# A change to a kernel

A Trainium2 kernel in raw Bass. Each change is traced through the code before it is run; then its result is given, and at the end why.

## The inputs

From the reference program:

~~~python
D_MODEL = 1024
BATCH = 1
SEQ = 256
DEPTH = 1
MEM_LEN = 256
ATT_HEADS = 8
ATT_HEAD_DIM = 64
ATT_WIDTH = ATT_HEADS * ATT_HEAD_DIM
MOBA_BLOCK = 256
MOBA_TOPK = 3
QUERY_CHUNK = 32
REL_BUCKETS = 32
REL_MAX_DIST = 128
CONV_WIDTH = D_MODEL // 2
CONV_K = 3
XATT_HEADS = 4
XATT_HEAD_DIM = 128
XATT_WIDTH = XATT_HEADS * XATT_HEAD_DIM
N_BRANCH = 3
N_EXPERTS = 32
TOP_K = 4
D_EXPERT = D_MODEL
SWIGLU_LIMIT = 7.0
SWIGLU_ALPHA = 1.702
ROUTE_BLOCK = 128
EPS = 1e-5
NEG = -1e30
IN_COLS = 3 * ATT_WIDTH + 3 * CONV_WIDTH + XATT_WIDTH + N_BRANCH * D_MODEL
kernel_name = "hybrid_moba_shortconv_xattn_moe"
_drawn_inputs = setup_inputs
def setup_inputs(seed: int = 0) -> dict:
    key = jax.random.key(seed)
    ks = jax.random.split(key, 24)
    f32 = jnp.float32
    L = DEPTH
    def nrm(k, shape, fan_in):
        return jax.random.normal(k, shape, f32) * (fan_in ** -0.5)
    def gain(k, shape):
        return 1.0 + 0.05 * jax.random.normal(k, shape, f32)
    return {
        "x": jax.random.normal(ks[0], (BATCH, SEQ, D_MODEL), f32),
        "mem": jax.random.normal(ks[1], (BATCH, MEM_LEN, D_MODEL), f32),
        "rel_bias": 0.3 * jax.random.normal(ks[2], (REL_BUCKETS, ATT_HEADS), f32),
        "norm_mix_g": gain(ks[3], (L, D_MODEL)),
        "w_in": nrm(ks[4], (L, D_MODEL, IN_COLS), D_MODEL),
        "b_gate": 0.1 * jax.random.normal(ks[5], (L, N_BRANCH, D_MODEL), f32),
        "conv_w": nrm(ks[6], (L, CONV_K, CONV_WIDTH), CONV_K),
        "norm_mem_g": gain(ks[7], (L, D_MODEL)),
        "w_mem_kv": nrm(ks[8], (L, D_MODEL, 2 * XATT_WIDTH), D_MODEL),
        "w_br_att": nrm(ks[9], (L, ATT_WIDTH, D_MODEL), ATT_WIDTH),
        "w_br_conv": nrm(ks[10], (L, CONV_WIDTH, D_MODEL), CONV_WIDTH),
        "w_br_xatt": nrm(ks[11], (L, XATT_WIDTH, D_MODEL), XATT_WIDTH),
        "w_out": nrm(ks[12], (L, D_MODEL, D_MODEL), D_MODEL),
        "norm_ffn_g": gain(ks[13], (L, D_MODEL)),
        "w_router": nrm(ks[14], (L, D_MODEL, N_EXPERTS), D_MODEL),
        "b_router": 0.01 * jax.random.normal(ks[15], (L, N_EXPERTS), f32),
        "w_gu": nrm(ks[16], (L, N_EXPERTS, D_MODEL, 2 * D_EXPERT), D_MODEL),
        "b_gu": 0.01 * jax.random.normal(ks[17], (L, N_EXPERTS, 2 * D_EXPERT), f32),
        "w_down": nrm(ks[18], (L, N_EXPERTS, D_EXPERT, D_MODEL), D_EXPERT),
        "b_down": 0.01 * jax.random.normal(ks[19], (L, N_EXPERTS, D_MODEL), f32),
        "norm_final_g": gain(ks[20], (D_MODEL,)),
    }
def setup_inputs(seed=0):
    import zlib
    import numpy as np
    out = dict(_drawn_inputs(seed))
    spreads = {}
    factors = {'norm_mem_g': 3.748, 'b_router': 3.136, 'b_gu': 8.0, 'b_down': 8.0}
    for name, (base, spread) in spreads.items():
        noise = np.random.default_rng([zlib.crc32(name.encode()), seed]).standard_normal(out[name].shape)
        drawn = base * np.exp(spread * noise) if base else spread * noise
        out[name] = __import__('jax').numpy.asarray(drawn.astype(out[name].dtype))
    for name, factor in factors.items():
        out[name] = (out[name] * factor).astype(out[name].dtype)
    return out
~~~

## The kernel

This version passes the check below. Parts that the changes do not touch are left out, as marked.

~~~python
import concourse.bass as bass
from concourse import mybir
import numpy as np
import math
from contextlib import ExitStack
P = 128
D = 1024
S = 256
M = 256
ATT_H, ATT_D = 8, 64
X_H, X_D = 4, 128
CONV = 512
E = 32
TOPK = 4
BUCKETS = 32
MAX_DIST = 128
EPS = 1e-5
NEG = -1e30
LIMIT = 7.0
ALPHA = 1.702
F = D
KC = D // P
TT = S // P
SLOTS = 64
PASSES = S // SLOTS
STEPS = PASSES * E
TOEP = 3 * P - 1
RING = 16
PIECE = 2048
DRING = 4
IN_ORDER = 4
QA, KA, VA, CB, CC, CU, QX, GL = 0, 512, 1024, 1536, 2048, 2560, 3072, 3584
PROJ = ([("w_mem_kv", 256 * j) for j in range(4)]
        + [("w_in", col + 256 * j) for col in (QA, KA, VA, CC, CU, QX, CB) for j in range(2)])
BRANCHES = [(1, "w_br_conv"), (0, "w_br_att"), (2, "w_br_xatt")]
GROUPS = [(b, w, half) for b, w in BRANCHES for half in range(2)]
N_PROJ = len(PROJ)
FIRST_HEAD = N_PROJ - ATT_H
N_MIX = N_PROJ + 3 * len(GROUPS) + 4
FIRST_CONV = PROJ.index(("w_in", CU))
HEADS = ATT_H + X_H
MIX_RING = 12
def merged_tile(n):
    return GROUPS[n // 2][2] * 4 + (n % 2) * 2
def mixer_slot(p):
    return (p + 8 - (N_MIX - MIX_RING)) % MIX_RING
def mixer_loads(p):
    return sum(mixer_slot(q) == mixer_slot(p) for q in range(p + 1))
def loads_before(slot):
    return sum(mixer_slot(q) == slot for q in range(N_MIX))
C_ID, C_TRI, C_SLOT, C_HALF, C_PICK = 0, P, 2 * P, 3 * P, 4 * P
C_KEPT = C_PICK + STEPS + 1
def shape_constants():
    c = np.zeros((P, C_KEPT + P), np.float32)
    r = np.arange(P)
    c[:, C_ID:C_ID + P] = np.eye(P)
    c[:, C_TRI:C_TRI + P] = np.triu(np.ones((P, P)), 1)
    c[:, C_SLOT:C_SLOT + P] = np.tile(np.arange(SLOTS), 2)[None]
    c[:, C_HALF:C_HALF + P] = (r[:, None] % (2 * E) // E) == (r[None] // SLOTS)
    c[:, C_PICK:C_KEPT] = (r[:, None] % E) == (np.arange(STEPS + 1)[None] % E)
    c[:, C_KEPT:] = np.eye(P)[::-1]
# ... lines 62 to 73 left out
def trunk_layer(nc, a, out, scratch):
    ctx = ExitStack()
    with ctx:
        build(nc, a, out, scratch, ctx)
def build(nc, a, out, scratch, ctx):
# ... lines 79 to 82 left out
    ALU = mybir.AluOpType
    ACT = mybir.ActivationFunctionType
    AX = mybir.AxisListType
    def sb(name, shape, dt=fp32):
        return nc.alloc_sbuf_tensor(name, shape, dt)
    at_of = {}
    def region(name, shape):
        tensor = sb(name, shape)
        at_of[name] = nc.sbuf_base - 4 * math.prod(shape[1:])
        return tensor
    def rounded(name, shape, where, at):
        return nc.alloc_sbuf_tensor_at(name, shape, fp32r, offset=at_of[where] + 4 * at)
    ring = region("ring", [P, RING, PIECE])
# ... lines 96 to 98 left out
    region_r = region("region_r", [P, 6152])
    scaT = [rounded("scaT0", [P, TT, P], "region_r", 256), rounded("scaT1", [P, TT, P], "region_r", 5000)]
    sel = rounded("sel", [P, P], "region_r", 5256)
    b_parts = rounded("b_parts", [P, 1024], "region_r", 2048)
# ... lines 103 to 105 left out
    mask = nc.alloc_sbuf_tensor_at("mask", [P, TT, E], mybir.dt.bfloat16,
                                   offset=at_of["region_r"] + 4 * 5384)
# ... lines 108 to 110 left out
    norm = sb("norm", [P, 4, 8])
    more_i32 = sb("more_i32", [1, 1], i32)
    best_u = sb("best_u", [P, TT, 8], u32)
    ident = consts[:, C_ID:C_ID + P]
    before = consts[:, C_TRI:C_TRI + P]
    slot_no = consts[:, C_SLOT:C_SLOT + P]
    half_of = consts[:, C_HALF:C_HALF + P]
    pick = consts[:, C_PICK:C_KEPT]
# ... lines 119 to 121 left out
    top, negtop, sums = stats[:, 0], stats[:, 1], stats[:, 2]
# ... lines 123 to 141 left out
    x2 = mem_nat
# ... lines 143 to 151 left out
    bias = region_r[:, 0:2048].rearrange("p (h k) -> p h k", h=ATT_H)
# ... lines 153 to 176 left out
    x2T = region_r[:, 0:2048].rearrange("p (c t) -> p c t", c=KC)
    logit_parts = region_r[:, 4096:4352]
    place = region_r[:, 4096:4096 + 2 * (STEPS + 2)].rearrange("p (t s) -> p t s", t=TT)
    wexp = region_r[:, 4356:4356 + 2 * (STEPS + 1)].rearrange("p (t s) -> p t s", t=TT)
    gat = region_r[:, 0:TT * 2 * SLOTS].rearrange("p (t s) -> p t s", t=TT)
    sca = region_r[:, 4740:4740 + TT * P].rearrange("p (t s) -> p t s", t=TT)
    w_slot = region_r[:, 6132:6133]
    g_pairs = region_r[:, 6140:6148]
    unused = region_r[:, 3584:3584 + TT * P]
    logit = region_r[:, 5316:5380].rearrange("p (t e) -> p t e", t=TT)
    best = region_r[:, 5476:5492].rearrange("p (t k) -> p t k", t=TT)
    best_i = region_r[:, 5492:5508].rearrange("p (t k) -> p t k", t=TT)
    elog = region_r[:, 5876:5940].rearrange("p (t e) -> p t e", t=TT)
    gain_out = ring[:, 8, 0:D]
    rank = region_r[:, 5508:5572].rearrange("p (t e) -> p t e", t=TT)
    small = region_r[:, 5572:5588]
    w_rt = region_r[:, 5588:5844].rearrange("p (c e) -> p c e", c=KC)
    b_rt = region_r[:, 5844:5876]
    wexpT = region_r[0:E, 5876:6132]
    bank = [nc.alloc_psum_tensor(f"bank{n}", [P, 512], fp32) for n in range(8)]
    acc = [bank[0:2], bank[2:4]]
    gate_ps, lin_ps, tr_ps, y_ps = bank[4], bank[5], bank[6], bank[7]
    def sem(name):
        return ctx.enter_context(nc.semaphore(name))
# ... lines 201 to 207 left out
    final_gain_in, out_done, g_pairs_in = sem("final_gain_in"), sem("out_done"), sem("g_pairs_in")
    piece_in = [sem(f"piece_in{n}") for n in range(RING)]
    down_in = [sem(f"down_in{n}") for n in range(DRING)]
    pieces_used, downs_used = sem("pieces_used"), sem("downs_used")
# ... lines 212 to 215 left out
    x2T_done, logit_parts_done, logits_done, rank_done = sem("x2T_done"), sem("logit_parts_done"), sem("logits_done"), sem("rank_done")
    wexpT_done, acc_done = sem("wexpT_done"), sem("acc_done")
    gathered, scaT_done, hidT_done = sem("gathered"), sem("scaT_done"), sem("hidT_done")
# ... lines 219 to 225 left out
    proj_sb, att_scores_read, top_ready = sem("proj_sb"), sem("att_scores_read"), sem("top_ready")
    probs_ready, merged_sb, x2_sb, h2_sb = sem("probs_ready"), sem("merged_sb"), sem("x2_sb"), sem("h2_sb")
    x2T_sb, logit_parts_sb, w_rt_ready, counting_ready = sem("x2T_sb"), sem("logit_parts_sb"), sem("w_rt_ready"), sem("counting_ready")
    best_ready, mask_sb, weights_sb, wexpT_sb = sem("best_ready"), sem("mask_sb"), sem("weights_sb"), sem("wexpT_sb")
    passes_ready = sem("passes_ready")
    gat_ready, sca_ready, sel_ready, xg_sb = sem("gat_ready"), sem("sca_ready"), sem("sel_ready"), sem("xg_sb")
    g_ready, up_read, hid_half, hid_ready = sem("g_ready"), sem("up_read"), sem("hid_half"), sem("hid_ready")
# ... lines 233 to 236 left out
    y_att_sb, gates_sb, router_exp = sem("y_att_sb"), sem("gates_sb"), sem("router_exp")
# ... lines 238 to 240 left out
    def _(sp):
        def mixer_piece(p, src, chunks):
            if p >= MIX_RING:
                sp.wait_ge(pieces_used, p - MIX_RING + 1)
            q = mixer_slot(p)
            sp.dma_start(ring[:, q, :].rearrange("p (c n) -> p c n", c=chunks), src).then_inc(piece_in[q], 16)
# ... lines 247 to 266 left out
        for j in range(4):
            mixer_piece(p, a["w_out"][0, j * 256:(j + 1) * 256, :].rearrange("(c p) n -> p c n", p=P), 2)
            p += 1
        sp.wait_ge(y_att_sb, ATT_H // 2 + X_H)
        sp.dma_start(x_again, a["x"][0].rearrange("(t p) d -> p t d", p=P)).then_inc(x_again_in, 16)
        def up_pair(expert, slot, m):
            sp.dma_start(ring[:, slot:slot + 2, :].rearrange("p k n -> p (k n)"),
                         a["w_gu"][0, bass.ds(expert, 1), m * 256:(m + 1) * 256, :]
                         .rearrange("e (p k) n -> p (e k n)", k=2)).then_inc(piece_in[slot], 16)
        def expert_up(expert, slot0, uses):
            for m in range(KC // 2):
                sp.wait_ge(pieces_used, uses + 2 * m + 1)
                up_pair(expert, slot0 + 2 * m, m)
        def down_piece(expert, j):
            sp.dma_start(dring[:, j, :], a["w_down"][0, bass.ds(expert, 1), j * 256:(j + 1) * 256, :]
                         .rearrange("e (p c) n -> p (e c n)", c=2)).then_inc(down_in[j], 16)
        def expert_down(expert, uses):
            for j in range(DRING):
                sp.wait_ge(downs_used, uses + j)
                down_piece(expert, j)
# ... lines 287 to 302 left out
        down_piece(0, 3)
        sp.wait_ge(passes_ready, 1)
        more = sp.value_load(more_i32[0:1, 0:1], min_val=0, max_val=PASSES - 1)
        with sp.Fori(0, more * (E // 2) + (E // 2 - 1 - IN_ORDER)) as i:
            expert_up((i * 2 + 2) % E, 8, i * 16 + (N_MIX - RING + 17))
            expert_down((i * 2 + 1) % E, i * 8 + 1)
            expert_up((i * 2 + 3) % E, 0, i * 16 + (N_MIX - RING + 25))
# ... lines 310 to 326 left out
    def _(pool):
        pool.wait_ge(dist_sb, 1)
        pool.dma_start(scratch[:, 0:TOEP], bias_of_dist).then_inc(scratch_out, 16)
        pool.wait_ge(scratch_out, 16)
        pool.dma_start(bias, bass.AP(scratch.tensor, 0, [[1, P], [384, ATT_H], [1, 2 * P]])).then_inc(bias_in, 16)
        pool.wait_ge(conv_parts, 2)
        pool.dma_start(b_gu, a["b_gu"]).then_inc(b_gu_in, 16)
        pool.wait_ge(merged_sb, 2 * len(GROUPS))
        pool.dma_start(w_rt, a["w_router"][0].rearrange("(c p) e -> p c e", p=P)).then_inc(router_in, 16)
        pool.dma_start(b_rt, a["b_router"].broadcast_to([P, E])).then_inc(router_in, 16)
        pool.dma_start(g_pairs.rearrange("p (m k) -> p m k", k=2),
                       bass.AP(a["rows"].tensor, 16 * P, [[2, P], [256, 4], [1, 2]])).then_inc(g_pairs_in, 16)
    @block.scalar
    def _(act):
# ... lines 341 to 345 left out
        def square_sums(src, into, n, t):
            act.activation(into[:, t, :], src[:, t, :], ACT.Square, accum_out=norm[:, n, t:t + 1]).then_inc(sq_done, 1)
        def root(n):
            act.wait_ge(mean_done, n + 2)
            act.activation(norm[:, n, 4:6], norm[:, n, 2:4], ACT.Sqrt).then_inc(root_done, 1)
        def w_high_part(p):
            if p >= N_MIX:
                return
            q = mixer_slot(p)
            act.wait_ge(piece_in[q], 16 * mixer_loads(p))
            if p >= 3:
                act.wait_ge(pieces_used, p - 2)
            act.activation(w_high[p % 3][:, :], ring[:, q, :], ACT.Copy).then_inc(w_high_ready, 1)
        def act_high_part(u, src, dst):
            act.wait_ge(gained, u + 1)
            t, half = u % 4 // 2, u % 2
            cut = (slice(None), slice(4 * half, 4 * half + 4), slice(t * P, (t + 1) * P))
            act.activation(dst[cut], src[cut], ACT.Copy).then_inc(act_high, 1)
# ... lines 364 to 399 left out
        def probsT_copy(hh):
            act.wait_ge(probsT_done, hh + 1)
            n = 384 if hh < ATT_H else 512
            act.activation(probsT[hh % 2][:, 0:n], bank[4][:, 0:n], ACT.Copy).then_inc(probsT_sb, 1)
        def pv_high(hh):
            if hh < ATT_H and hh % 2 == 0:
                return
            u, dst = ((hh // 2, y_att_high[:, hh // 2, :]) if hh < ATT_H else
                      (hh - ATT_H // 2, y_x_high[:, hh - ATT_H, :]))
            act.wait_ge(pv_done, u + 1)
            act.activation(dst, bank[5][:, 0:256], ACT.Copy).then_inc(y_att_high_ready, 1)
        def heads(j):
            if 0 <= j - 2 < HEADS:
                probsT_copy(j - 2)
            if 0 <= j - 3 < HEADS:
                pv_high(j - 3)
            if 0 <= j < HEADS:
                exp(j)
# ... lines 418 to 427 left out
        def sigmoid(n):
            b, _, half = GROUPS[n // 2]
            act.wait_ge(pieces_used, N_PROJ + 3 * (n // 2) + n % 2 + 1)
            if n >= 2:
                act.wait_ge(merged_sb, n - 1)
            for k in range(2):
                tile = b * 8 + half * 4 + (n % 2) * 2 + k
                last = act.activation(sig[n % 2][:, k * 256:k * 256 + 256], bank[n % 2][:, k * 256:k * 256 + 256],
                                      ACT.Sigmoid, bias=b_gate[:, tile:tile + 1])
            last.then_inc(gates_sb, 1)
        def merged_high_part(n):
            if n < 8:
                return
            tile = merged_tile(n)
            act.wait_ge(merged_sb, n + 1)
            act.activation(merged_high[:, tile:tile + 2, :], merged[:, tile:tile + 2, :], ACT.Copy)\
                .then_inc(merged_high_ready, 1)
# ... lines 445 to 462 left out
        for t in range(TT):
            act.wait_ge(x2_sb, 2 * t + 2)
            act.wait_ge(sq_done, 2 * TT + t)
            square_sums(x2, squares2, 2, t)
        root(2)
        act.wait_ge(best_ready, 1)
        for t in range(TT):
            last = act.activation(elog[:, t, :], logit[:, t, :], ACT.Exp, bias=small[:, t:t + 1])
        last.then_inc(router_exp, 1)
        for t in range(TT):
            act.activation(h2[:, t, :].rearrange("p (m k q) -> p m k q", m=4, k=2),
                           x2[:, t, :].rearrange("p (m q k) -> p m k q", m=4, k=2),
                           ACT.Copy, scale=norm[:, 2, 6 + t:7 + t]).then_inc(h2_sb, 1)
        act.wait_ge(wexpT_done, 1)
        act.activation(wexpT, bank[7][0:E, 0:TT * P], ACT.Copy).then_inc(wexpT_sb, 1)
        act.wait_ge(passes_ready, 1)
        more = act.value_load(more_i32[0:1, 0:1], min_val=0, max_val=PASSES - 1)
        with act.Fori(0, more * (E // 2) + E // 2) as i:
            for u in range(2):
                s = i * 2 + u
                act.wait_ge(g_ready, s + 1)
                act.activation(sg, g_sb, ACT.Sigmoid, scale=ALPHA).then_inc(sig_ready, 1)
                act.wait_ge(scaT_done, s + 1)
                act.wait_ge(y_ready, s + 1)
# ... lines 487 to 504 left out
    def _(dve):
        steps = [0]
        def link(ins):
            steps[0] += 1
            ins.then_inc(dve_step, 1)
            dve.wait_ge(dve_step, steps[0])
# ... lines 511 to 514 left out
        def rstd(n):
            dve.wait_ge(sq_done, TT * (n + 1))
            dve.tensor_scalar(norm[:, n, 2:4], norm[:, n, 0:2], 1.0 / D, EPS, ALU.mult, ALU.add).then_inc(mean_done, 1)
            dve.wait_ge(root_done, n + 1)
            ins = dve.reciprocal(norm[:, n, 6:8], norm[:, n, 4:6])
            if n == 1:
                ins.then_inc(x_rstd_ready, 1)
            else:
                link(ins)
        def with_gain(ps, gain, dst, half, t, done):
            g4 = gain[:, 4 * half:4 * half + 4].unsqueeze(2).broadcast_to([P, 4, P])
            dve.tensor_tensor(dst[:, 4 * half:4 * half + 4, t * P:(t + 1) * P],
                              ps[:, :].rearrange("p (c t) -> p c t", c=4), g4, ALU.mult).then_inc(done, 1)
        dve.wait_ge(cols_done, 1)
        dve.tensor_copy(cols[:, :], bank[2][:, 0:60]).then_inc(cols_sb, 1)
        def act_low_part(u, src, high, low):
            dve.wait_ge(act_high, u + 1)
            t, half = u % 4 // 2, u % 2
            cut = (slice(None), slice(4 * half, 4 * half + 4), slice(t * P, (t + 1) * P))
            dve.tensor_tensor(low[cut], src[cut], high[cut].bitcast(fp32), ALU.subtract).then_inc(hT_parts, 1)
        def w_low_part(p):
            if p >= N_MIX:
                return
            q = mixer_slot(p)
            dve.wait_ge(w_high_ready, p + 1)
            dve.tensor_tensor(w_low[q][:, :], ring[:, q, :], w_high[p % 3][:, :].bitcast(fp32), ALU.subtract)\
                .then_inc(w_low_ready, 1)
# ... lines 542 to 622 left out
        def head_norm(hh):
            dve.wait_ge(exp_done, hh + 1)
            link(dve.reciprocal(top[:, hh, :], sums[:, hh, :]))
            pr = probs[hh % 2]
            cuts = (slice(0, 256), slice(256, 384 if hh < ATT_H else 512))
            for n, cut in enumerate(cuts):
                last = dve.tensor_scalar(pr[:, cut], pr[:, cut], top[:, hh, n:n + 1], None, ALU.mult)
            last.then_inc(probs_ready, 1)
        def pv_low(hh):
            if hh < ATT_H and hh % 2 == 0:
                return
            u = hh // 2 if hh < ATT_H else hh - ATT_H // 2
            high, low, k = (y_att_high, y_att_low, hh // 2) if hh < ATT_H else (y_x_high, y_x_low, hh - ATT_H)
            dve.wait_ge(y_att_high_ready, u + 1)
            dve.tensor_tensor(low[:, k, :], bank[5][:, 0:256], high[:, k, :].bitcast(fp32), ALU.subtract)\
                .then_inc(y_att_sb, 1)
        def heads_before(j):
            if 0 <= j - 4 < HEADS:
                pv_low(j - 4)
            if 0 <= j - 1 < HEADS:
                head_norm(j - 1)
        def conv_low(k):
            dve.wait_ge(conv_high, k // 2 + 1)
            dve.tensor_tensor(y_conv_low[:, k:k + 2, :], y_conv[:, k:k + 2, :],
                              y_conv_high[:, k:k + 2, :].bitcast(fp32), ALU.subtract).then_inc(conv_parts, 1)
# ... lines 648 to 682 left out
        def merged_low_part(n):
            if n < 8:
                return
            tile = merged_tile(n)
            dve.wait_ge(merged_high_ready, n - 7)
            dve.tensor_tensor(merged_low[:, tile:tile + 2, :], merged[:, tile:tile + 2, :],
                              merged_high[:, tile:tile + 2, :].bitcast(fp32), ALU.subtract).then_inc(merged_parts, 1)
# ... lines 690 to 713 left out
        dve.wait_ge(router_in, 32)
        dve.tensor_tensor(w_rt, w_rt, g_ffn.unsqueeze(2).broadcast_to([P, KC, E]), ALU.mult).then_inc(w_rt_ready, 1)
        dve.wait_ge(consts_in, 16)
        dve.tensor_copy(counting[:, 0, :], before).then_inc(counting_ready, 1)
        link(dve.memset(zero[:, :], 0.0))
        dve.tensor_copy(scaT[1][:, :, :].rearrange("p t s -> p (t s)"), zero[:, 0:1].broadcast_to([P, TT * P])).then_inc(scaT_sb, 1)
        dve.tensor_copy(y_parts[:, :], zero[:, 0:1].broadcast_to([P, 1024])).then_inc(y_ready, 1)
        dve.memset(stats[:, 0, 0:1, :], 0.0).then_inc(hidT_sb, 1)
        dve.memset(stats[:, 1, 0:1, :], 0.0).then_inc(up_read, 1)
        dve.wait_ge(x_again_in, 16)
        for t in range(TT):
            for half in range(2):
# ... lines 726 to 729 left out
                cut = slice(half * 512, half * 512 + 512)
                dve.tensor_tensor(x2[:, t, cut], bank[2 + 2 * t + half][:, :], x_again[:, t, cut], ALU.add).then_inc(x2_sb, 1)
        for u in range(2):
            dve.wait_ge(x2T_done, u + 3)
            dve.tensor_copy(x2T[:, 4 * u:4 * u + 4, P:2 * P], bank[u][:, :].rearrange("p (c t) -> p c t", c=4))\
                .then_inc(x2T_sb, 1)
        for t in range(TT):
            dve.wait_ge(logit_parts_done, t + 1)
            dve.tensor_copy(logit_parts[:, t * P:(t + 1) * P], bank[4 - t][:, 0:P]).then_inc(logit_parts_sb, 1)
        rstd(2)
        dve.wait_ge(logits_done, 1)
        for t in range(TT):
            last = dve.scalar_tensor_tensor(logit[:, t, :], bank[5][:, t * E:(t + 1) * E], norm[:, 2, 6 + t:7 + t], b_rt,
                                            ALU.mult, ALU.add)
        link(last)
        dve.max(best[:, 0, :], logit[:, 0, :])
        link(dve.max(best[:, 1, :], logit[:, 1, :]))
        dve.tensor_scalar(small[:, 0:2], best[:, :, 0], -1.0, None, ALU.mult).then_inc(best_ready, 1)
        dve.max_index(best_u[:, 0, :], best[:, 0, :], logit[:, 0, :])
        link(dve.max_index(best_u[:, 1, :], best[:, 1, :], logit[:, 1, :]))
        link(dve.tensor_copy(best_i, best_u[:, :, :]))
        for k in range(TOPK):
            for t in range(TT):
                if k == 0:
                    last = dve.tensor_scalar(mask[:, t, :], slot_no[:, 0:E], best_i[:, t, 0:1], None, ALU.is_equal)
                else:
                    last = dve.scalar_tensor_tensor(mask[:, t, :], slot_no[:, 0:E], best_i[:, t, k:k + 1],
                                                    mask[:, t, :], ALU.is_equal, ALU.add)
            if k < TOPK - 1:
                link(last)
        last.then_inc(mask_sb, 1)
        dve.wait_ge(rank_done, 1)
        link(dve.scalar_tensor_tensor(rank, bank[4][:, 0:TT * E].rearrange("p (t e) -> p t e", t=TT), 1.0, mask[:, :, :],
                                      ALU.add, ALU.mult))
        link(dve.tensor_scalar(place[:, :, 0:E], rank, -1.0, None, ALU.add))
        def gather_matrices(s):
            for t in range(TT):
                for k in range(2):
                    last = dve.tensor_scalar(gat[:, t, k * SLOTS:(k + 1) * SLOTS], slot_no[:, 0:SLOTS],
                                             place[:, t, bass.ds(s + k, 1)], None, ALU.is_equal)
            last.then_inc(gat_ready, 1)
        def gathered_half(ps, n, half):
            dve.tensor_tensor(xg[n][:, 4 * half:4 * half + 4, :], ps[:, :].rearrange("p (c s) -> p c s", c=4),
                              g_pairs[:, 4 * half:4 * half + 4].unsqueeze(2).broadcast_to([P, 4, 2 * SLOTS]), ALU.mult)\
                .then_inc(xg_sb, 1)
        def scatter_matrix(s):
            for t in range(TT):
                last = dve.tensor_scalar(sca[:, t, :], slot_no, place[:, t, bass.ds(s, 1)], wexp[:, t, bass.ds(s, 1)],
                                         ALU.is_equal, ALU.mult)
            last.then_inc(sca_ready, 1)
        def bias_selector(s):
            dve.tensor_scalar(sel[:, :], half_of, pick[:, bass.ds(s, 1)], None, ALU.mult).then_inc(sel_ready, 1)
        gather_matrices(0)
        for b in range(1, PASSES):
            dve.tensor_scalar(place[:, :, b * E:(b + 1) * E], rank, -1.0 - SLOTS * b, None, ALU.add)
        link(dve.tensor_reduce(small[:, 6:7], bank[4][:, TT * E:(TT + 1) * E], AX.X, ALU.max))
        link(dve.tensor_scalar(small[:, 7:8], small[:, 6:7], float(SLOTS), None, ALU.is_gt))
        for b in range(2, PASSES):
            link(dve.scalar_tensor_tensor(small[:, 6 + b:7 + b], small[:, 6:7], float(SLOTS * b),
                                          small[:, 5 + b:6 + b], ALU.is_gt, ALU.add))
        dve.tensor_copy(more_i32[0:1, 0:1], small[0:1, 5 + PASSES:6 + PASSES]).then_inc(passes_ready, 1)
        dve.wait_ge(router_exp, 1)
        dve.wait_ge(mask_sb, 1)
        link(dve.tensor_tensor(elog, elog, mask[:, :, :], ALU.mult))
        link(dve.tensor_reduce(small[:, 2:4], elog, AX.X, ALU.add))
        link(dve.reciprocal(small[:, 4:6], small[:, 2:4]))
        for t in range(TT):
            for b in range(PASSES):
                last = dve.tensor_scalar(wexp[:, t, b * E:(b + 1) * E], elog[:, t, :], small[:, 4 + t:5 + t], None, ALU.mult)
        dve.memset(wexp[:, :, STEPS:], 0.0)
        last = dve.memset(place[:, :, STEPS:], -1.0)
        last.then_inc(weights_sb, 1)
        bias_selector(0)
        dve.wait_ge(g_pairs_in, 16)
        dve.wait_ge(gathered, 1)
        gathered_half(tr_ps, 0, 0)
        dve.wait_ge(gathered, 2)
        gathered_half(lin_ps, 0, 1)
        dve.wait_ge(weights_sb, 1)
        scatter_matrix(0)
        more = dve.value_load(more_i32[0:1, 0:1], min_val=0, max_val=PASSES - 1)
# ... lines 811 to 852 left out
    def _(pe):
        mm, transpose = pe.matmul, pe.transpose
        def parts(p, chunks):
            pe.wait_ge(w_low_ready, p + 1)
            return [w.rearrange("p (c n) -> p c n", c=chunks) for w in (w_high[p % 3][:, :], w_low[mixer_slot(p)][:, :])]
        def halves_of_first(chunks):
            pe.wait_ge(w_low_half, 1)
            return [w.rearrange("p (c n) -> p c n", c=chunks) for w in (w_high[0][:, :], w_low[mixer_slot(0)][:, :])]
        def product(dst, lhsT, rhs, at_l, at_r, first, last):
            for n, (l, r) in enumerate(((0, 0), (0, 1), (1, 0))):
                ins = mm(dst, lhsT[l][at_l], rhs[r][at_r], start=first and n == 0, stop=last and n == 2)
            return ins
        def transposed(src, u, out_bank, done):
            t, half = u // 2, u % 2
            for c in range(4):
                last = transpose(out_bank[:, c * P:(c + 1) * P], src[:, t, (4 * half + c) * P:(4 * half + c + 1) * P], ident)
            last.then_inc(done, 1)
# ... lines 870 to 913 left out
        def probs_transposed(hh):
            pe.wait_ge(probs_ready, hh + 1)
            if hh:
                pe.wait_ge(probsT_sb, hh)
            pr, dst = probs[hh % 2], bank[4]
            moves = ([(0, 256), (128, 0), (256, 128)] if hh < ATT_H else
                     [(k * 256 + t * P, t * 256 + k * P) for k in range(2) for t in range(TT)])
            for to, at in moves:
                last = transpose(dst[:, to:to + P], pr[:, at:at + P], ident)
            last.then_inc(probsT_done, 1)
# ... lines 924 to 941 left out
        def heads(j):
            if 0 <= j < HEADS:
                scores(j)
            if 0 <= j - 2 < HEADS:
                probs_transposed(j - 2)
            if 0 <= j - 3 < HEADS:
                values(j - 3)
# ... lines 949 to 975 left out
        def gate_logits(n):
            w = parts(N_PROJ + 3 * (n // 2) + n % 2, KC)
            if n < 2:
                pe.wait_ge(proj_sb, N_PROJ - 1 + n)
            else:
                pe.wait_ge(gates_sb, n - 1)
            for k in range(2):
                for c in range(KC):
                    last = product(bank[n % 2][:, k * 256:k * 256 + 256], w, (hT_high, hT_low),
                                   (slice(None), c, slice(k * P, (k + 1) * P)), (slice(None), c, slice(0, S)),
                                   c == 0, c == KC - 1)
            last.then_inc(pieces_used, 1)
# ... lines 988 to 1013 left out
        for j in range(4):
# ... lines 1015 to 1023 left out
                                              (slice(None), k, slice(half * 512, half * 512 + 512)), c == 0, c == KC - 1)
                if j == 3 and n in (1, 3, 5):
                    last.then_inc(mixed_done, 1)
            last.then_inc(pieces_used, 1)
        def scatter(n, t, stop):
            for half in range(2):
                last = mm(acc[t][half][:, :], scaT[n][:, t, :], y_parts[:, half * 512:half * 512 + 512], start=False, stop=stop)
            return last
        pe.wait_ge(merged_sb, 12)
        pe.wait_ge(gates_sb, 12)
        for u in range(4):
            pe.wait_ge(x2_sb, u + 1)
            transposed(x2, u, bank[(6, 7, 0, 1)[u]], x2T_done)
        pe.wait_ge(w_rt_ready, 1)
        for t in range(TT):
            pe.wait_ge(x2T_sb if t else x2T_copied, 2)
            for c in range(KC):
                at = 32 * (c % 4)
                last = mm(bank[4 - t][at:at + 32, 0:P], w_rt[:, c, :], x2T[:, c, t * P:(t + 1) * P],
                          start=(c < 4), stop=(c >= 4))
            last.then_inc(logit_parts_done, 1)
        pe.wait_ge(consts_in, 16)
        for t in range(TT):
            pe.wait_ge(logit_parts_sb, t + 1)
            last = mm(bank[5][:, t * E:(t + 1) * E], logit_parts[:, t * P:(t + 1) * P], pick[:, 0:E], start=True, stop=True)
        last.then_inc(logits_done, 1)
        for t in range(TT):
            for half in range(2):
                mm(acc[t][half][:, :], ident, x2[:, t, half * 512:half * 512 + 512], start=True, stop=False)
        pe.wait_ge(counting_ready, 1)
        pe.wait_ge(mask_sb, 1)
        triangle, ones = counting[:, 0, :], counting[:, 1, :]
        mm(bank[4][:, 0:E], triangle, mask[:, 0, :], start=True, stop=True)
        mm(bank[4][:, E:2 * E], ones, mask[:, 0, :], start=True, stop=False)
        mm(bank[4][:, E:2 * E], triangle, mask[:, 1, :], start=False, stop=True)
        mm(bank[4][:, 2 * E:3 * E], ones, mask[:, 0, :], start=True, stop=False)
        mm(bank[4][:, 2 * E:3 * E], ones, mask[:, 1, :], start=False, stop=True).then_inc(rank_done, 1)
        def gather(ps, half):
            for c in range(4):
                for t in range(TT):
                    at = (4 * half + c) * P
                    last = mm(ps[:, c * P:(c + 1) * P], h2[:, t, at:at + P], gat[:, t, :],
                              start=(t == 0), stop=(t == TT - 1))
            last.then_inc(gathered, 1)
        def bias_rows(k):
            mm((gate_ps, lin_ps)[k][:, :], sel[:, :], b_parts[:, k * 512:k * 512 + 512], start=True, stop=False)
        pe.wait_ge(h2_sb, TT)
        pe.wait_ge(gat_ready, 1)
        gather(tr_ps, 0)
        gather(lin_ps, 1)
        pe.wait_ge(weights_sb, 1)
        for t in range(TT):
            last = transpose(bank[7][0:E, t * P:(t + 1) * P], wexp[:, t, 0:E], ident)
        last.then_inc(wexpT_done, 1)
        pe.wait_ge(wexpT_sb, 1)
        pe.wait_ge(sel_ready, 1)
        pe.wait_ge(xg_sb, 2)
        bias_rows(1)
        more = pe.value_load(more_i32[0:1, 0:1], min_val=0, max_val=PASSES - 1)
        with pe.Fori(0, more * (E // 4) + E // 4) as i:
            for u in range(4):
                s = i * 4 + u
# ... lines 1086 to 1088 left out
                for c in range(KC):
                    if u % 2 == 0 and c % 4 == 0:
                        pe.wait_ge(xg_sb, s + 1 + c // 4)
                    if c % 2 == 0:
                        pe.wait_ge(piece_in[slot0 + c], i * 32 + 16 * (u // 2) + 16 * (loads_before(slot0 + c) + 1))
                    for k, ps in enumerate((gate_ps, lin_ps)):
                        for half in range(2):
                            last = mm(ps[64 * half:64 * half + 64, :], xg[u // 2][:, c, 64 * (u % 2):64 * (u % 2) + 64],
                                      ring[:, slot0 + c, k * F + half * 512:k * F + half * 512 + 512],
                                      start=False, stop=(c == KC - 1))
                    last.then_inc(pieces_used, 1)
                pe.wait_ge(y_ready, s + 1)
                pe.wait_ge(sca_ready, s + 1)
                for t in range(TT):
                    last = transpose(y_ps[:, t * P:(t + 1) * P], sca[:, t, :], ident)
                last.then_inc(scaT_done, 1)
                pe.wait_ge(xg_sb, s + 2)
                if u % 2 == 0:
                    pe.wait_ge(gat_ready, i * 2 + (u // 2 + 2))
                gather(tr_ps, u % 2)
                pe.wait_ge(scaT_sb, s + 1)
                scatter((u + 1) % 2, 0, False)
                pe.wait_ge(hid_ready, s + 1)
# ... lines 1112 to 1140 left out
_INS = ["x", "mem", "rel_bias", "norm_mix_g", "w_in", "b_gate", "conv_w", "norm_mem_g", "w_mem_kv",
        "w_br_att", "w_br_conv", "w_br_xatt", "w_out", "norm_ffn_g", "w_router", "b_router",
        "w_gu", "b_gu", "w_down", "b_down", "norm_final_g"]
def kernel(**inputs):
# ... lines 1145 to 1158 left out
    for name, value in given.items():
        arrays[f"in_{name}_dram"] = value
        args[name] = nc.dram_tensor(f"in_{name}_dram", value.shape, _mybir.dt.from_np(value.dtype), kind="ExternalInput").ap()
    out = nc.dram_tensor("out_0_dram", (1, S, D), _mybir.dt.float32, kind="ExternalOutput").ap()
    scratch = nc.dram_tensor("bias_scratch", [ATT_H, 384], _mybir.dt.float32, kind="Internal").ap()
# ... lines 1164 to 1167 left out
~~~

## The check

Each version is built for the chip and then run in the instruction-level simulator with its race detector on. The run must end, and the outputs must be finite and agree with the reference within bounds. A version can fail by a data race, a semaphore race, a deadlock, NaN or inf, wrong values, a read of memory that it has not written, or a refusal by the build. The simulator fills memory that was never written with NaN and refuses most reads of bytes that still belong to an earlier tile.

## Change 1, to the kernel above

~~~diff
--- before.py
+++ after.py
@@ -55,7 +55,7 @@
     r = np.arange(P)
     c[:, C_ID:C_ID + P] = np.eye(P)
     c[:, C_TRI:C_TRI + P] = np.triu(np.ones((P, P)), 1)
-    c[:, C_SLOT:C_SLOT + P] = np.tile(np.arange(SLOTS), 2)[None]
+    c[:, C_SLOT:C_SLOT + P] = np.tile(np.arange(1, SLOTS + 1), 2)[None]
     c[:, C_HALF:C_HALF + P] = (r[:, None] % (2 * E) // E) == (r[None] // SLOTS)
     c[:, C_PICK:C_KEPT] = (r[:, None] % E) == (np.arange(STEPS + 1)[None] % E)
     c[:, C_KEPT:] = np.eye(P)[::-1]
@@ -183,12 +183,12 @@
     w_slot = region_r[:, 6132:6133]
     g_pairs = region_r[:, 6140:6148]
     unused = region_r[:, 3584:3584 + TT * P]
-    logit = region_r[:, 5316:5380].rearrange("p (t e) -> p t e", t=TT)
+    logit = region_r[:, 5508:5572].rearrange("p (t e) -> p t e", t=TT)
     best = region_r[:, 5476:5492].rearrange("p (t k) -> p t k", t=TT)
-    best_i = region_r[:, 5492:5508].rearrange("p (t k) -> p t k", t=TT)
     elog = region_r[:, 5876:5940].rearrange("p (t e) -> p t e", t=TT)
     gain_out = ring[:, 8, 0:D]
-    rank = region_r[:, 5508:5572].rearrange("p (t e) -> p t e", t=TT)
+    expert_no = region_r[:, 5416:5448]
+    chosen = region_r[:, 3072:3328].rearrange("p (t k e) -> p t k e", t=TT, k=TOPK)
     small = region_r[:, 5572:5588]
     w_rt = region_r[:, 5588:5844].rearrange("p (c e) -> p c e", c=KC)
     b_rt = region_r[:, 5844:5876]
@@ -226,6 +226,7 @@
     proj_sb, att_scores_read, top_ready = sem("proj_sb"), sem("att_scores_read"), sem("top_ready")
     probs_ready, merged_sb, x2_sb, h2_sb = sem("probs_ready"), sem("merged_sb"), sem("x2_sb"), sem("h2_sb")
     x2T_sb, logit_parts_sb, w_rt_ready, counting_ready = sem("x2T_sb"), sem("logit_parts_sb"), sem("w_rt_ready"), sem("counting_ready")
+    h2_scale_ready, place_ready = sem("h2_scale_ready"), sem("place_ready")
     best_ready, mask_sb, weights_sb, wexpT_sb = sem("best_ready"), sem("mask_sb"), sem("weights_sb"), sem("wexpT_sb")
     passes_ready = sem("passes_ready")
     gat_ready, sca_ready, sel_ready, xg_sb = sem("gat_ready"), sem("sca_ready"), sem("sel_ready"), sem("xg_sb")
@@ -273,6 +274,9 @@
             sp.dma_start(ring[:, slot:slot + 2, :].rearrange("p k n -> p (k n)"),
                          a["w_gu"][0, bass.ds(expert, 1), m * 256:(m + 1) * 256, :]
                          .rearrange("e (p k) n -> p (e k n)", k=2)).then_inc(piece_in[slot], 16)
+        def up_single(expert, slot, c):
+            sp.dma_start(ring[:, slot, :], a["w_gu"][0, bass.ds(expert, 1), c // 2 * 256:(c // 2 + 1) * 256, :]
+                         .rearrange("e (p k) n -> p (e k n)", k=2)[:, c % 2 * PIECE:(c % 2 + 1) * PIECE]).then_inc(piece_in[slot], 16)
         def expert_up(expert, slot0, uses):
             for m in range(KC // 2):
                 sp.wait_ge(pieces_used, uses + 2 * m + 1)
@@ -303,7 +307,16 @@
         down_piece(0, 3)
         sp.wait_ge(passes_ready, 1)
         more = sp.value_load(more_i32[0:1, 0:1], min_val=0, max_val=PASSES - 1)
-        with sp.Fori(0, more * (E // 2) + (E // 2 - 1 - IN_ORDER)) as i:
+        for c in range(2):
+            sp.wait_ge(pieces_used, N_MIX + c + 1)
+            up_single(2, 8 + c, c)
+        for m in range(1, KC // 2):
+            sp.wait_ge(pieces_used, N_MIX + 2 * m + 2)
+            up_pair(2, 8 + 2 * m, m)
+        expert_down(1, 1)
+        expert_up(3, 0, N_MIX - RING + 25)
+        expert_down(2, 5)
+        with sp.Fori(1, more * (E // 2) + (E // 2 - 1 - IN_ORDER)) as i:
             expert_up((i * 2 + 2) % E, 8, i * 16 + (N_MIX - RING + 17))
             expert_down((i * 2 + 1) % E, i * 8 + 1)
             expert_up((i * 2 + 3) % E, 0, i * 16 + (N_MIX - RING + 25))
@@ -465,16 +478,17 @@
             act.wait_ge(sq_done, 2 * TT + t)
             square_sums(x2, squares2, 2, t)
         root(2)
-        act.wait_ge(best_ready, 1)
-        for t in range(TT):
-            last = act.activation(elog[:, t, :], logit[:, t, :], ACT.Exp, bias=small[:, t:t + 1])
-        last.then_inc(router_exp, 1)
+        act.wait_ge(h2_scale_ready, 1)
         for t in range(TT):
             act.activation(h2[:, t, :].rearrange("p (m k q) -> p m k q", m=4, k=2),
                            x2[:, t, :].rearrange("p (m q k) -> p m k q", m=4, k=2),
                            ACT.Copy, scale=norm[:, 2, 6 + t:7 + t]).then_inc(h2_sb, 1)
+        act.wait_ge(best_ready, 1)
+        for t in range(TT):
+            last = act.activation(elog[:, t, :], logit[:, t, :], ACT.Exp, bias=small[:, t:t + 1])
+        last.then_inc(router_exp, 1)
         act.wait_ge(wexpT_done, 1)
-        act.activation(wexpT, bank[7][0:E, 0:TT * P], ACT.Copy).then_inc(wexpT_sb, 1)
+        act.activation(wexpT, tr_ps[0:E, 0:TT * P], ACT.Copy).then_inc(wexpT_sb, 1)
         act.wait_ge(passes_ready, 1)
         more = act.value_load(more_i32[0:1, 0:1], min_val=0, max_val=PASSES - 1)
         with act.Fori(0, more * (E // 2) + E // 2) as i:
@@ -517,7 +531,10 @@
             dve.tensor_scalar(norm[:, n, 2:4], norm[:, n, 0:2], 1.0 / D, EPS, ALU.mult, ALU.add).then_inc(mean_done, 1)
             dve.wait_ge(root_done, n + 1)
             ins = dve.reciprocal(norm[:, n, 6:8], norm[:, n, 4:6])
-            if n == 1:
+            if n == 2:
+                ins.then_inc(h2_scale_ready, 1)
+                dve.wait_ge(h2_scale_ready, 1)
+            elif n == 1:
                 ins.then_inc(x_rstd_ready, 1)
             else:
                 link(ins)
@@ -715,6 +732,10 @@
         dve.tensor_tensor(w_rt, w_rt, g_ffn.unsqueeze(2).broadcast_to([P, KC, E]), ALU.mult).then_inc(w_rt_ready, 1)
         dve.wait_ge(consts_in, 16)
         dve.tensor_copy(counting[:, 0, :], before).then_inc(counting_ready, 1)
+        def bias_selector(s):
+            dve.tensor_scalar(sel[:, :], half_of, pick[:, bass.ds(s, 1)], None, ALU.mult).then_inc(sel_ready, 1)
+        bias_selector(0)
+        link(dve.tensor_scalar(expert_no, slot_no[:, 0:E], -1.0, None, ALU.add))
         link(dve.memset(zero[:, :], 0.0))
         dve.tensor_copy(scaT[1][:, :, :].rearrange("p t s -> p (t s)"), zero[:, 0:1].broadcast_to([P, TT * P])).then_inc(scaT_sb, 1)
         dve.tensor_copy(y_parts[:, :], zero[:, 0:1].broadcast_to([P, 1024])).then_inc(y_ready, 1)
@@ -735,39 +756,32 @@
                 .then_inc(x2T_sb, 1)
         for t in range(TT):
             dve.wait_ge(logit_parts_done, t + 1)
-            dve.tensor_copy(logit_parts[:, t * P:(t + 1) * P], bank[4 - t][:, 0:P]).then_inc(logit_parts_sb, 1)
+            dve.tensor_copy(logit_parts[:, t * P:(t + 1) * P], bank[6 + t][:, 0:P]).then_inc(logit_parts_sb, 1)
         rstd(2)
         dve.wait_ge(logits_done, 1)
         for t in range(TT):
-            last = dve.scalar_tensor_tensor(logit[:, t, :], bank[5][:, t * E:(t + 1) * E], norm[:, 2, 6 + t:7 + t], b_rt,
+            last = dve.scalar_tensor_tensor(logit[:, t, :], bank[6][:, t * E:(t + 1) * E], norm[:, 2, 6 + t:7 + t], b_rt,
                                             ALU.mult, ALU.add)
         link(last)
         dve.max(best[:, 0, :], logit[:, 0, :])
         link(dve.max(best[:, 1, :], logit[:, 1, :]))
-        dve.tensor_scalar(small[:, 0:2], best[:, :, 0], -1.0, None, ALU.mult).then_inc(best_ready, 1)
         dve.max_index(best_u[:, 0, :], best[:, 0, :], logit[:, 0, :])
         link(dve.max_index(best_u[:, 1, :], best[:, 1, :], logit[:, 1, :]))
-        link(dve.tensor_copy(best_i, best_u[:, :, :]))
-        for k in range(TOPK):
-            for t in range(TT):
-                if k == 0:
-                    last = dve.tensor_scalar(mask[:, t, :], slot_no[:, 0:E], best_i[:, t, 0:1], None, ALU.is_equal)
-                else:
-                    last = dve.scalar_tensor_tensor(mask[:, t, :], slot_no[:, 0:E], best_i[:, t, k:k + 1],
-                                                    mask[:, t, :], ALU.is_equal, ALU.add)
-            if k < TOPK - 1:
-                link(last)
-        last.then_inc(mask_sb, 1)
+        link(dve.tensor_tensor(chosen, expert_no.unsqueeze(1).unsqueeze(1).broadcast_to([P, TT, TOPK, E]),
+                               best_u[:, :, 0:TOPK].unsqueeze(3).broadcast_to([P, TT, TOPK, E]), ALU.is_equal))
+        with nc.allow_low_precision("sums of a few ones"):
+            dve.tensor_reduce(mask[:, :, :], chosen.rearrange("p t k e -> p t e k"), AX.X, ALU.add).then_inc(mask_sb, 1)
+        dve.tensor_scalar(small[:, 0:2], best[:, :, 0], -1.0, None, ALU.mult).then_inc(best_ready, 1)
+        dve.wait_ge(mask_sb, 1)
         dve.wait_ge(rank_done, 1)
-        link(dve.scalar_tensor_tensor(rank, bank[4][:, 0:TT * E].rearrange("p (t e) -> p t e", t=TT), 1.0, mask[:, :, :],
-                                      ALU.add, ALU.mult))
-        link(dve.tensor_scalar(place[:, :, 0:E], rank, -1.0, None, ALU.add))
+        dve.scalar_tensor_tensor(place[:, :, 0:E], bank[7][:, 0:TT * E].rearrange("p (t e) -> p t e", t=TT), 1.0,
+                                 mask[:, :, :], ALU.add, ALU.mult).then_inc(place_ready, 1)
+        dve.wait_ge(place_ready, 1)
         def gather_matrices(s):
-            for t in range(TT):
-                for k in range(2):
-                    last = dve.tensor_scalar(gat[:, t, k * SLOTS:(k + 1) * SLOTS], slot_no[:, 0:SLOTS],
-                                             place[:, t, bass.ds(s + k, 1)], None, ALU.is_equal)
-            last.then_inc(gat_ready, 1)
+            dve.tensor_tensor(gat.rearrange("p t (k s) -> p t k s", k=2),
+                              slot_no[:, 0:SLOTS].unsqueeze(1).unsqueeze(1).broadcast_to([P, TT, 2, SLOTS]),
+                              place[:, :, bass.ds(s, 2)].unsqueeze(3).broadcast_to([P, TT, 2, SLOTS]),
+                              ALU.is_equal).then_inc(gat_ready, 1)
         def gathered_half(ps, n, half):
             dve.tensor_tensor(xg[n][:, 4 * half:4 * half + 4, :], ps[:, :].rearrange("p (c s) -> p c s", c=4),
                               g_pairs[:, 4 * half:4 * half + 4].unsqueeze(2).broadcast_to([P, 4, 2 * SLOTS]), ALU.mult)\
@@ -777,34 +791,31 @@
                 last = dve.tensor_scalar(sca[:, t, :], slot_no, place[:, t, bass.ds(s, 1)], wexp[:, t, bass.ds(s, 1)],
                                          ALU.is_equal, ALU.mult)
             last.then_inc(sca_ready, 1)
-        def bias_selector(s):
-            dve.tensor_scalar(sel[:, :], half_of, pick[:, bass.ds(s, 1)], None, ALU.mult).then_inc(sel_ready, 1)
         gather_matrices(0)
-        for b in range(1, PASSES):
-            dve.tensor_scalar(place[:, :, b * E:(b + 1) * E], rank, -1.0 - SLOTS * b, None, ALU.add)
-        link(dve.tensor_reduce(small[:, 6:7], bank[4][:, TT * E:(TT + 1) * E], AX.X, ALU.max))
+        link(dve.tensor_reduce(small[:, 6:7], bank[7][:, TT * E:(TT + 1) * E], AX.X, ALU.max))
         link(dve.tensor_scalar(small[:, 7:8], small[:, 6:7], float(SLOTS), None, ALU.is_gt))
         for b in range(2, PASSES):
             link(dve.scalar_tensor_tensor(small[:, 6 + b:7 + b], small[:, 6:7], float(SLOTS * b),
                                           small[:, 5 + b:6 + b], ALU.is_gt, ALU.add))
         dve.tensor_copy(more_i32[0:1, 0:1], small[0:1, 5 + PASSES:6 + PASSES]).then_inc(passes_ready, 1)
+        for b in range(1, PASSES):
+            dve.tensor_scalar(place[:, :, b * E:(b + 1) * E], place[:, :, 0:E], float(-SLOTS * b), None, ALU.add)
+        dve.wait_ge(g_pairs_in, 16)
+        dve.wait_ge(gathered, 1)
+        gathered_half(tr_ps, 0, 0)
         dve.wait_ge(router_exp, 1)
         dve.wait_ge(mask_sb, 1)
         link(dve.tensor_tensor(elog, elog, mask[:, :, :], ALU.mult))
         link(dve.tensor_reduce(small[:, 2:4], elog, AX.X, ALU.add))
         link(dve.reciprocal(small[:, 4:6], small[:, 2:4]))
         for t in range(TT):
-            for b in range(PASSES):
-                last = dve.tensor_scalar(wexp[:, t, b * E:(b + 1) * E], elog[:, t, :], small[:, 4 + t:5 + t], None, ALU.mult)
+            dve.tensor_scalar(wexp[:, t, 0:STEPS].rearrange("p (b e) -> p b e", b=PASSES),
+                              elog[:, t, :].unsqueeze(1).broadcast_to([P, PASSES, E]), small[:, 4 + t:5 + t], None, ALU.mult)
         dve.memset(wexp[:, :, STEPS:], 0.0)
         last = dve.memset(place[:, :, STEPS:], -1.0)
         last.then_inc(weights_sb, 1)
-        bias_selector(0)
-        dve.wait_ge(g_pairs_in, 16)
-        dve.wait_ge(gathered, 1)
-        gathered_half(tr_ps, 0, 0)
         dve.wait_ge(gathered, 2)
-        gathered_half(lin_ps, 0, 1)
+        gathered_half(y_ps, 0, 1)
         dve.wait_ge(weights_sb, 1)
         scatter_matrix(0)
         more = dve.value_load(more_i32[0:1, 0:1], min_val=0, max_val=PASSES - 1)
@@ -1024,40 +1035,50 @@
                                               (slice(None), k, slice(half * 512, half * 512 + 512)), c == 0, c == KC - 1)
                 if j == 3 and n in (1, 3, 5):
                     last.then_inc(mixed_done, 1)
+                if j == 3 and n == 5:
+                    pe.wait_ge(merged_sb, 12)
+                    for u in range(2):
+                        pe.wait_ge(x2_sb, u + 1)
+                        transposed(x2, u, bank[6 + u], x2T_done)
             last.then_inc(pieces_used, 1)
         def scatter(n, t, stop):
             for half in range(2):
                 last = mm(acc[t][half][:, :], scaT[n][:, t, :], y_parts[:, half * 512:half * 512 + 512], start=False, stop=stop)
             return last
-        pe.wait_ge(merged_sb, 12)
-        pe.wait_ge(gates_sb, 12)
-        for u in range(4):
-            pe.wait_ge(x2_sb, u + 1)
-            transposed(x2, u, bank[(6, 7, 0, 1)[u]], x2T_done)
-        pe.wait_ge(w_rt_ready, 1)
-        for t in range(TT):
+        def logit_parts_of(t):
             pe.wait_ge(x2T_sb if t else x2T_copied, 2)
             for c in range(KC):
                 at = 32 * (c % 4)
-                last = mm(bank[4 - t][at:at + 32, 0:P], w_rt[:, c, :], x2T[:, c, t * P:(t + 1) * P],
+                last = mm(bank[6 + t][at:at + 32, 0:P], w_rt[:, c, :], x2T[:, c, t * P:(t + 1) * P],
                           start=(c < 4), stop=(c >= 4))
             last.then_inc(logit_parts_done, 1)
+        pe.wait_ge(w_rt_ready, 1)
+        logit_parts_of(0)
+        pe.wait_ge(gates_sb, 12)
+        for u in range(2, 4):
+            pe.wait_ge(x2_sb, u + 1)
+            transposed(x2, u, bank[u - 2], x2T_done)
+        logit_parts_of(1)
         pe.wait_ge(consts_in, 16)
         for t in range(TT):
             pe.wait_ge(logit_parts_sb, t + 1)
-            last = mm(bank[5][:, t * E:(t + 1) * E], logit_parts[:, t * P:(t + 1) * P], pick[:, 0:E], start=True, stop=True)
+            last = mm(bank[6][:, t * E:(t + 1) * E], logit_parts[:, t * P:(t + 1) * P], pick[:, 0:E], start=True, stop=True)
         last.then_inc(logits_done, 1)
+        def bias_rows(k):
+            mm((gate_ps, lin_ps)[k][:, :], sel[:, :], b_parts[:, k * 512:k * 512 + 512], start=True, stop=False)
         for t in range(TT):
             for half in range(2):
                 mm(acc[t][half][:, :], ident, x2[:, t, half * 512:half * 512 + 512], start=True, stop=False)
+        pe.wait_ge(sel_ready, 1)
+        bias_rows(1)
         pe.wait_ge(counting_ready, 1)
         pe.wait_ge(mask_sb, 1)
         triangle, ones = counting[:, 0, :], counting[:, 1, :]
-        mm(bank[4][:, 0:E], triangle, mask[:, 0, :], start=True, stop=True)
-        mm(bank[4][:, E:2 * E], ones, mask[:, 0, :], start=True, stop=False)
-        mm(bank[4][:, E:2 * E], triangle, mask[:, 1, :], start=False, stop=True)
-        mm(bank[4][:, 2 * E:3 * E], ones, mask[:, 0, :], start=True, stop=False)
-        mm(bank[4][:, 2 * E:3 * E], ones, mask[:, 1, :], start=False, stop=True).then_inc(rank_done, 1)
+        mm(bank[7][:, 0:E], triangle, mask[:, 0, :], start=True, stop=True)
+        mm(bank[7][:, E:2 * E], ones, mask[:, 0, :], start=True, stop=False)
+        mm(bank[7][:, E:2 * E], triangle, mask[:, 1, :], start=False, stop=True)
+        mm(bank[7][:, 2 * E:3 * E], ones, mask[:, 0, :], start=True, stop=False)
+        mm(bank[7][:, 2 * E:3 * E], ones, mask[:, 1, :], start=False, stop=True).then_inc(rank_done, 1)
         def gather(ps, half):
             for c in range(4):
                 for t in range(TT):
@@ -1065,21 +1086,17 @@
                     last = mm(ps[:, c * P:(c + 1) * P], h2[:, t, at:at + P], gat[:, t, :],
                               start=(t == 0), stop=(t == TT - 1))
             last.then_inc(gathered, 1)
-        def bias_rows(k):
-            mm((gate_ps, lin_ps)[k][:, :], sel[:, :], b_parts[:, k * 512:k * 512 + 512], start=True, stop=False)
         pe.wait_ge(h2_sb, TT)
         pe.wait_ge(gat_ready, 1)
         gather(tr_ps, 0)
-        gather(lin_ps, 1)
+        pe.wait_ge(passes_ready, 1)
+        gather(y_ps, 1)
+        more = pe.value_load(more_i32[0:1, 0:1], min_val=0, max_val=PASSES - 1)
+        pe.wait_ge(xg_sb, 1)
         pe.wait_ge(weights_sb, 1)
         for t in range(TT):
-            last = transpose(bank[7][0:E, t * P:(t + 1) * P], wexp[:, t, 0:E], ident)
+            last = transpose(tr_ps[0:E, t * P:(t + 1) * P], wexp[:, t, 0:E], ident)
         last.then_inc(wexpT_done, 1)
-        pe.wait_ge(wexpT_sb, 1)
-        pe.wait_ge(sel_ready, 1)
-        pe.wait_ge(xg_sb, 2)
-        bias_rows(1)
-        more = pe.value_load(more_i32[0:1, 0:1], min_val=0, max_val=PASSES - 1)
         with pe.Fori(0, more * (E // 4) + E // 4) as i:
             for u in range(4):
                 s = i * 4 + u
@@ -1089,6 +1106,8 @@
                 for c in range(KC):
                     if u % 2 == 0 and c % 4 == 0:
                         pe.wait_ge(xg_sb, s + 1 + c // 4)
+                    if u == 2 and c == 1:
+                        pe.wait_ge(piece_in[slot0 + c], 16 * (loads_before(slot0 + c) + 1))
                     if c % 2 == 0:
                         pe.wait_ge(piece_in[slot0 + c], i * 32 + 16 * (u // 2) + 16 * (loads_before(slot0 + c) + 1))
                     for k, ps in enumerate((gate_ps, lin_ps)):
@@ -1105,6 +1124,8 @@
                 pe.wait_ge(xg_sb, s + 2)
                 if u % 2 == 0:
                     pe.wait_ge(gat_ready, i * 2 + (u // 2 + 2))
+                if u == 0:
+                    pe.wait_ge(wexpT_sb, 1)
                 gather(tr_ps, u % 2)
                 pe.wait_ge(scaT_sb, s + 1)
                 scatter((u + 1) % 2, 0, False)
~~~

### Trace

**Step 1. The hunks.**
- `C_SLOT` now holds 1..64 twice instead of 0..63.
- `logit` moves to `region_r` 5508:5572. `best_i` and `rank` go; `expert_no` 5416:5448 and `chosen` 3072:3328 arrive.
- New semaphores are `h2_scale_ready` and `place_ready`.
- SP gains `up_single`. Trip 0 is peeled, and the loop starts at 1.
- ACT scales `h2` before the router exp, and `wexpT` is read from `tr_ps` (bank 6).
- `rstd(2)` increments `h2_scale_ready`.
- DVE runs `bias_selector(0)` early. Logit parts are read from banks 6/7, logits from 6, ranks from 7. `mask` comes from one compare and one reduce. `place`, `gat` and `wexp` are reworked, and the second gathered half comes from `y_ps` (bank 7).
- PE transposes x2 units 0 and 1 inside the last w_out piece. Router products move to banks 6/7, `bias_rows(1)` moves earlier, ranks go to bank 7, and new waits sit on `piece_in` and `wexpT_sb`.

**Step 2. One-based slots.** Does an unselected token match a slot? `place` is (count + 1) × mask: 0 when unselected, otherwise 1, 2, and so on. Slots are 1..64, so 0 never matches. In pass 1 the offset is -64: place 65 becomes 1, 128 becomes 64, and unselected becomes -64. In pass 3 the offset is -192, so 256 becomes 64. Column `STEPS` is memset to -1. `expert_no` is `slot_no[:, 0:E]` minus 1, giving 0..31, and is linked before use. Every printed user of `slot_no` agrees.

**Step 3. The peeled SP trip.** The old trip 0 waited at `N_MIX - RING + 17 + 2m + 1` = N_MIX + 2 + 2m. The peeled pairs m = 1..3 wait for `N_MIX + 2 * m + 2`, which is identical. The singles wait for N_MIX + 1 (slot 8) and N_MIX + 2 (slot 9), each after PE has used that chunk. `expert_down(1, 1)` and `expert_up(3, 0, N_MIX - RING + 25)` equal the body at i = 0; `expert_down(2, 5)` fits the next four downs, though the matching body line is left out. With more = 0 the loop runs 1..10, one trip fewer.

What does PE wait for? At i = 0, u = 2, c = 0 it is 16 + 16(L + 1) on slot 8, where L is the slot's mixer loads. Expert 0's load makes L + 1 and the single makes L + 2. Slot 9's single increments `piece_in[9]`, to L(9) + 1 if expert 0 came as a pair counted on `piece_in[8]`. The old PE code waited on even slots only, which requires that. The new wait `if u == 2 and c == 1` asks for exactly that count. Later trips find it already met and rely on the pair's count in slot 8.

**Step 4. Early transposes.** At j = 3, n = 5 PE waits for `x2_sb` 1 and 2. Those additions read banks 2 and 3, announced by `mixed_done` at n = 1 and 3, so nothing waits on n = 6 or 7. DVE's earlier waits include `router_in`, `consts_in` and `x_again_in`, none of which needs this PE point. Banks 6 and 7 are protected by the retained `merged_sb` 12, and banks 0 and 1 by `gates_sb` 12 before units 2 and 3. `last` inside `transposed` is local, so the following increment still belongs to the product. ACT's copy into `x2T` may now run beside products n = 6 and 7, which read the merged parts; the addresses of those parts are left out, so no finding follows.

**Step 5. Router banks.** `logit_parts_of(0)` writes bank 6 after `x2T_copied` 2, so ACT has read banks 6 and 7. Part 1 writes bank 7. The first logits product enters bank 6 after `logit_parts_sb` 1, while DVE can only still be reading bank 7: different banks. Ranks enter bank 7 after `mask_sb`, which DVE gives after both copies. Start flags in bank 7 open one column group after another, and each is finished before the next start clears the bits.

**Step 6. `bias_rows(1)` early.** It starts bank 5. The last reader there was the fourth x2 addition, covered by `x2_sb` 4 at unit 3. No printed write to bank 5 starts between it and the loop, since `gather` now uses bank 7, so the accumulation survives. `sel` occupies 5256:5384; the old `logit` overlapped it, and the moved one does not. `mask` ends at 5416 and `expert_no` starts there. The writer of `b_parts` is left out, as are any earlier owners of 5256:5448 and 3072:3328.

**Step 7. Are the new DVE operands legal?** `chosen` compares fp32 `expert_no` with u32 `best_u`, three free dimensions each. The Trainium skill's Vector engine page says integers are converted and computed in fp32, exact below 2^24; indices are at most 31. `gat` reads `place` with steps 130, 1, 0: also three free dimensions, all SBUF and starting at partition 0. The reduction to bf16 is wrapped in `allow_low_precision`, and its sums are 0 or 1. `max_index` is linked before the compare, and the compare before the reduce. The rank operation has a single PSUM input, bank 7.

**Step 8. Same-engine reads on DVE.** The skill says DRAIN does not make a read after a write safe without a semaphore. `place` is covered by `place_ready` before `gat` and before later passes; `mask` by `mask_sb`; the `rstd(2)` result by `h2_scale_ready`. Later `place` passes and `wexp` precede the `weights_sb` increment, which is awaited before `scatter_matrix(0)`. These close.

**Step 9. Head of the loop.** `gather(tr_ps, 0)` writes bank 6 after DVE read the logits. `gather(y_ps, 1)` waits for `passes_ready`, which follows the max reduction of bank 7. The wexp transpose enters bank 6 after `xg_sb` 1, hence after DVE read it. ACT reads bank 6, and `wexpT_sb` guards the next gather there. The sca transposes enter bank 7 after `xg_sb` 2, awaited at c = 4 of u = 0.

Could this circle? DVE needs `gathered` 1, then `router_exp`; ACT needs `best_ready`, given earlier. PE's second gather needs only `passes_ready`, issued before DVE's first gathered wait. No cycle forms. `elog` is last read before `weights_sb`, so `wexpT` can overwrite it safely.

**Step 10. ACT order.** `h2` waits for `h2_scale_ready`, which comes after DVE's reciprocal. Exp then reads `logit` and `small`; nothing printed overwrites 5508:5572 now that `rank` is gone.

**Step 11. Weighing.** No printed line yields a fault. The riskiest new access is the gather into bank 7 while ranks still stand there, closed by `pe.wait_ge(passes_ready, 1)`. The remaining doubt is unseen aliasing in `region_r`. The forecast is that the version will pass.

Verdict before the run: it passes the check (chance of passing: 77 in 100).

### Result

The version passed the check. It also gave the right result on a Trainium2 chip.

## Why change 1 passed

A near version read memory that it had not written, or went out of bounds:

~~~text
RuntimeError: Attempt to read data for sbuf tensor sel_51 (id: 13) accessed memory that's potentially conflicting with
  - region_r (line 87, 
~~~

From that version to this one:

~~~diff
--- before.py
+++ after.py
@@ -184,9 +184,9 @@
     g_pairs = region_r[:, 6140:6148]
     unused = region_r[:, 3584:3584 + TT * P]
-    logit = region_r[:, 5316:5380].rearrange("p (t e) -> p t e", t=TT)
+    logit = region_r[:, 5508:5572].rearrange("p (t e) -> p t e", t=TT)
     best = region_r[:, 5476:5492].rearrange("p (t k) -> p t k", t=TT)
     elog = region_r[:, 5876:5940].rearrange("p (t e) -> p t e", t=TT)
     gain_out = ring[:, 8, 0:D]
-    expert_no = region_r[:, 5508:5540]
+    expert_no = region_r[:, 5416:5448]
     chosen = region_r[:, 3072:3328].rearrange("p (t k e) -> p t k e", t=TT, k=TOPK)
     small = region_r[:, 5572:5588]
~~~

The weakest place is `region_r` around `sel`. `sel` holds 128 words from 5256, so 5256:5384. The change hoists `bias_selector(0)` ahead of the router, while `bias_rows(1)` reads `sel` after the logits products. Whatever DVE writes in between must avoid those words. `logit = region_r[:, 5508:5572]` does: those words are free because `rank` is gone.

The near version kept `logit` at 5316:5380, inside `sel`. DVE wrote `sel`, then `logit` over 64 of its 128 columns, and a read through `sel` met bytes last written through `region_r`. That matches the message, which names `sel_51` and `region_r`. The message is cut, but the diff settles the pair: of the two views that it moves, only the old `logit` shares words with `sel`. `expert_no` had to leave 5508:5540 because `chosen` reads it after `logit` is written; 5416:5448 begins where `mask` ends.

In the kernel before the change the same overlap was harmless: `bias_selector(0)` came after the last DVE use of `logit` and after `dve.wait_ge(router_exp, 1)`, so `logit` was dead.

The deciding rule comes from the message and the task's check: in the simulator, most reads must take bytes under the name that last wrote them. The overlap itself is in the code. Wrong bias rows from the near version on a chip are likely; not run.

The trace in hindsight. Step 6 decided it: "`sel` occupies 5256:5384; the old `logit` overlapped it, and the moved one does not". Step 10 adds that nothing printed overwrites the new `logit` words. 

Step 11 ranks the gather into bank 7 as riskiest; that access is closed as stated, yet the near version broke at the aliasing of step 6.

Step 3 infers from PE's old waits how expert 0 was loaded, step 4 assumes how `mixed_done` guards the additions, and step 5 rests on an unprinted increment of `x2T_copied`; those lines are left out. The pass and the chip result settle the open doubts about earlier owners of 5256:5448 and 3072:3328 as far as those runs show.

To carry over. When a buffer that shares bytes with others is written earlier than before, list every write to those bytes between its new write and its last read, and move any neighbour that was safe only by being dead first.
